# A change to a kernel

A Trainium2 kernel in Tile. Each change is traced through the code before it is run; then its result is given, and at the end why.

## The inputs

From the reference program:

~~~python
D_MODEL = 1024
BATCH = 1
SEQ = 256
DEPTH = 2
HEAD_DIM = 64
N_RET_HEADS = 6
N_ATTN_HEADS = 6
N_GMLP_GROUPS = 4
GMLP_GROUP_DIM = 64
RET_WIDTH = N_RET_HEADS * HEAD_DIM
ATTN_WIDTH = N_ATTN_HEADS * HEAD_DIM
GMLP_WIDTH = N_GMLP_GROUPS * GMLP_GROUP_DIM
MIX_WIDTH = RET_WIDTH + ATTN_WIDTH + GMLP_WIDTH
IN_PROJ_WIDTH = 4 * RET_WIDTH + 3 * ATTN_WIDTH + 2 * GMLP_WIDTH
RET_CHUNK = 128
GMLP_CHUNK = 128
DILATED_PATTERNS = ((128, 1), (512, 4), (2048, 16))
ROPE_THETA = 10000.0
FFN_HIDDEN = ((8 * D_MODEL + 3 * 256 - 1) // (3 * 256)) * 256
EPS = 1e-6
DEPTH_2 = 1
GRID_W = 64
CTX_LEN = 256
SSD_EXPAND = 2
D_INNER = SSD_EXPAND * D_MODEL
SSD_HEADDIM = 64
SSD_HEADS = D_INNER // SSD_HEADDIM
SSD_GROUPS = 4
SSD_STATE = 128
SSD_CONV = 5
SSD_CHUNK = 128
D_BC = SSD_GROUPS * SSD_STATE
D_XBC = D_INNER + 2 * D_BC
POOL_WINDOWS = (2, 4, 8, 16)
POOL_WIDTH = D_MODEL
POOL_GROUPS = len(POOL_WINDOWS)
POOL_GROUP_DIM = POOL_WIDTH // POOL_GROUPS
MOE_GROUPS = 4
def setup_inputs(seed=0):
    out = dict(first_inputs(seed))
    for name, value in second_inputs(seed + 1).items():
        if name != "x":
            out[name + "_2"] = value
    return out
def setup_inputs(seed=0):
    import zlib
    import numpy as np
    out = dict(_drawn_inputs(seed))
    spreads = {}
    factors = {'ctx_2': 8.0,
     'c_ctx_2': 8.0,
     'b_gate_2': 6.802,
     'conv_b_2': 57.187,
     'd_skip_2': 64.0,
     'ssd_norm_g_2': 5.235,
     'ln2_b_2': 2.971,
     'b_router_group_2': 20.561,
     'b_router_expert_2': 8.0}
    for name, (base, spread) in spreads.items():
        noise = np.random.default_rng([zlib.crc32(name.encode()), seed]).standard_normal(out[name].shape)
        drawn = base * np.exp(spread * noise) if base else spread * noise
        out[name] = __import__('jax').numpy.asarray(drawn.astype(out[name].dtype))
    for name, factor in factors.items():
        out[name] = (out[name] * factor).astype(out[name].dtype)
    return out
~~~

## The kernel

This version passes the check below. Parts that the changes do not touch are left out, as marked.

~~~python
import math
from contextlib import ExitStack
import numpy as np
import concourse.bass as bass
import concourse.tile as tile
from concourse import mybir
F32 = mybir.dt.float32
F32R = mybir.dt.float32r
I32 = mybir.dt.int32
AF = mybir.ActivationFunctionType
OP = mybir.AluOpType
AX = mybir.AxisListType
PSUM = bass.MemoryType.PSUM
P = 128
S = 256
# ... lines 16 to 23 left out
ALPHA = 2.0 ** 0.25
# ... lines 25 to 46 left out
V_CB = 160
# ... lines 48 to 68 left out
def consts():
# ... lines 70 to 76 left out
    t = np.arange(S)[:, None]
    s = np.arange(S)[None, :]
# ... lines 79 to 87 left out
    for h in range(NH):
        g = 1.0 - 2.0 ** (-5.0 - h)
        d = np.arange(S)[None, :] - p[:, None]
        dm[:, h] = np.where(d >= 0, g ** np.maximum(d, 0), 0.0) * 0.125
    pm = np.zeros((S, 4, S), np.float64)
    r, q = np.arange(S) // 64, np.arange(S) % 64
    for g, k in enumerate((2, 4, 8, 16)):
# ... lines 95 to 99 left out
        pm[:, g, :] = (w - np.eye(S)).T
    return {
        "cst": c,
        "dmask": np.concatenate([dm.reshape(P, NH * 256), ab], 1).astype(np.float32),
        "pmat": np.ascontiguousarray(pm.reshape(2, P, 4, S).transpose(1, 0, 2, 3)).reshape(P, 2048).astype(np.float32),
    }
def prep(inputs):
# ... lines 107 to 116 left out
    za = np.stack([np.stack([kpn(w_in[l][:, c:c + 384], 4, 384)[0] for _, c in Z_CHUNKS]) for l in range(DEPTH)])
# ... lines 118 to 139 left out
    o["vr"] = np.ascontiguousarray(wr.reshape(8, P, 36).transpose(1, 0, 2)).reshape(P, 288)
    o["ctxT"] = np.ascontiguousarray(a["ctx_2"][0].T.reshape(8, P, S).transpose(1, 0, 2)).reshape(P, 2048)
# ... lines 142 to 163 left out
Z_INDEX = {n: i for i, (n, _) in enumerate(Z_CHUNKS)}
class Task:
    def __init__(self, gen):
        self.gen, self.due, self.after, self.done = gen, 0.0, None, False
# ... lines 168 to 177 left out
class Emit:
    def __init__(self, ctx, tc, A, out):
# ... lines 180 to 185 left out
        self.per = ec(tc.tile_pool(name="per", bufs=1))
# ... lines 187 to 194 left out
        self.pr = ec(tc.tile_pool(name="pr", bufs=1))
        self.mw = ec(tc.tile_pool(name="mw", bufs=1))
# ... lines 197 to 199 left out
        per, pr = self.per, self.pr
        self.x = [per.tile([P, D], F32, name=f"x{t}") for t in range(2)]
        self.cp = per.tile([P, C_N - C_ID], F32, name="cp")
        self.ident, self.io64, self.io8 = (self.cp[:, a - C_ID:b - C_ID]
# ... lines 204 to 215 left out
        self.vr = pr.tile([P, 288], F32, name="vr")
# ... lines 217 to 251 left out
    def mm(self, out, l, r, start=True, stop=True, cost=1.0):
        self.nc.tensor.matmul(out, l, r, start=start, stop=stop)
        n = 1
        for v in out.shape[1:]:
            n *= v
        self.clk += cost * max(n, 64) * (1 if r.dtype == F32R else 4) / 2400.0
    def tr(self, out, src, ident=None):
        self.nc.tensor.transpose(out, src, self.ident if ident is None else ident)
        self.clk += 0.21
    def mm3(self, ps, lh, ll, rh, rl, first, last):
        self.mm(ps, lh, rh, first, False)
        self.mm(ps, lh, rl, False, False)
        self.mm(ps, ll, rh, False, last)
# ... lines 265 to 284 left out
    def pump(self):
# ... lines 286 to 289 left out
        while self.nsp < NSPL:
# ... lines 291 to 305 left out
            self.nc.scalar.activation(hi, s, AF.Copy)
# ... lines 307 to 337 left out
    def ps(self, pool):
        self.n += 1
        return pool.tile([P, 512], F32, tag=pool.name, name=f"{pool.name}{self.n}_{self.ph}")
    def pA(self):
        return self.ps(self.pa)
    def pB(self):
        return self.ps(self.pb)
    def pT(self):
        return self.ps(self.pt)
    def a4(self, name, dt=F32):
        self.n += 1
        return self.ar.tile([P, 1024], dt, tag="a4", name=f"{name}_{self.n}")
    def b4(self, name):
        self.n += 1
        return self.ar2.tile([P, 1024], F32, tag="b4", name=f"{name}_{self.n}")
    def m(self, n=512, dt=F32):
        self.n += 1
        return self.mp.tile([P, 512], dt, tag="m", name=f"m_{self.n}")[:, :n]
# ... lines 356 to 359 left out
    def quarter(self, name, dt=F32R):
        return self.a4(name, dt).rearrange("p (k s) -> p k s", k=4)
    def pair(self, name):
        return Pair([self.quarter(name + "h"), self.quarter(name + "h")],
                    [self.quarter(name + "l"), self.quarter(name + "l")])
    def split(self, src, hi, lo):
        self.nc.scalar.activation(hi, src, AF.Copy)
        self.nc.vector.tensor_tensor(lo, src, hi.bitcast(F32), op=OP.subtract)
    def rstd(self, out, ssq, scale, eps, n):
        self.nc.vector.tensor_scalar(out, ssq, scale, eps, op0=OP.mult, op1=OP.add)
# ... lines 370 to 379 left out
    def natural(self, X, ps, key, n, kh, first, last):
        for i in range(2):
            hi, lo = self.half(key, i)
            for t in range(2):
                sl = slice(t * P, (t + 1) * P)
                for k in range(2):
                    kk = 4 * kh + 2 * i + k
                    c = slice(k * n, (k + 1) * n)
                    self.mm3(ps[t], X.h(kk)[:, sl], X.l(kk)[:, sl], hi[:, c], lo[:, c],
                             first and i == 0 and k == 0, last and i == 1 and k == 1)
            self.done()
    def natural_last(self, X, ps, key, n, kh):
        w = [self.half(key, i) for i in range(2)]
        for t in range(2):
            sl = slice(t * P, (t + 1) * P)
            for k in range(4):
                hi, lo = w[k // 2]
                c = slice((k % 2) * n, (k % 2 + 1) * n)
                self.mm3(ps[t], X.h(4 * kh + k)[:, sl], X.l(4 * kh + k)[:, sl], hi[:, c], lo[:, c], False, k == 3)
        self.done(2)
    def columns(self, ps, key, i, xs):
        hi, lo = self.half(key, i)
        n = len(xs)
        for k, (xh, xl) in enumerate(xs):
            c = slice(k * P, (k + 1) * P)
            self.mm3(ps, hi[:, c], lo[:, c], xh, xl, k == 0, k == n - 1)
        self.done()
    def transposes(self, src, k0):
        ps = self.pT()
        for k in range(2):
            for t in range(2):
                self.tr(ps[:, k * 256 + t * P:k * 256 + (t + 1) * P], src[t][:, (k0 + k) * P:(k0 + k + 1) * P])
        return ps.rearrange("p (k s) -> p k s", k=2)
    def scaled_split(self, ps, X, o, g):
        c = [self.vec[:, g + i:g + i + 1] for i in range(2)]
        for i in range(2):
            self.nc.scalar.activation(X.h(o + i), ps[:, i], AF.Copy, scale=c[i])
        for i in range(2):
            self.nc.vector.scalar_tensor_tensor(X.l(o + i), ps[:, i], c[i], X.h(o + i).bitcast(F32), op0=OP.mult, op1=OP.subtract)
    def transpose_scaled(self, src, X, gcol, k0=0, k1=8, dst0=None):
        d = k0 if dst0 is None else dst0
        for k in range(k0, k1, 2):
            ps = self.transposes(src, k)
            self.scaled_split(ps, X, d + k - k0, gcol + k)
            yield 0.8
    def make_plan(self):
# ... lines 426 to 438 left out
        for l in range(DEPTH):
            u = 0
            for nm in Z_ORDER:
                for kh in range(2):
                    if nm == "gg":
                        w(("z", l, nm, kh), A["wzb"][l, kh])
                    else:
                        w(("z", l, nm, kh), A["wza"][l, Z_INDEX[nm], kh], 1536)
# ... lines 447 to 491 left out
    def rope_tables(self):
        nc, per = self.nc, self.pr
# ... lines 494 to 514 left out
        for off, i in ((math.pi / 2, 0), (0.0, 1)):
# ... lines 516 to 524 left out
            for j in range(2):
                nc.scalar.activation(self.cs[:, :, i, j, :], v, AF.Sin, scale=-1.0 if j == 0 and i == 1 else 1.0)
    def post_add(self, ps, g):
# ... lines 528 to 531 left out
        for n in range(2):
            sl = slice(n * 512, (n + 1) * 512)
# ... lines 534 to 538 left out
    def gain_row(self, row):
        g = self.a4("gain")
        self.nc.gpsimd.dma_start(g, self.A["rows"][row:row + 1, :].partition_broadcast(P))
        return g
    def ffn_norm(self, l, hx):
# ... lines 544 to 547 left out
        xn = [self.a4("xn"), self.a4("xn")]
# ... lines 549 to 551 left out
        yield from self.transpose_scaled(xn, hx, V_GFFN + 8 * l)
    def z_norm(self, l, hx):
        nc = self.nc
        yield from self.transpose_scaled(self.x, hx, V_GMIX + 8 * l)
# ... lines 556 to 564 left out
    def rope(self, ps, dst):
# ... lines 566 to 576 left out
        for p0, np_ in ((0, 2), (2, 1)):
            pt = self.pT()
            for p in range(np_):
                for t in range(2):
                    self.tr(pt[:, p * 256 + t * P:p * 256 + (t + 1) * P], rot[t][:, (p0 + p) * P:(p0 + p + 1) * P])
            nc.scalar.activation(dst[:, p0:p0 + np_, :], pt[:, :np_ * 256].rearrange("p (a s) -> p a s", a=np_), AF.Copy)
            yield 0.8
    def group_norm(self, dst, src, t, ng, wait):
        nc = self.nc
        m, r = self.small(t, ng), self.small(t, ng)
        sv = self.a4("sq")[:, :t * ng * 64].rearrange("p (t g d) -> p t g d", t=t, g=ng)
# ... lines 588 to 596 left out
    def weigh(self, py, j, sT, v, h):
        hs = slice(h * 64, (h + 1) * 64)
        self.mm(py[:, 0, j, :], sT[:, 0:128], v[:, 0, hs])
        self.mm(py[:, 1, j, :], sT[:, 128:256], v[:, 0, hs], True, False)
        self.mm(py[:, 1, j, :], sT[:, 256:384], v[:, 1, hs], False, True)
    def heads_bank(self):
        return self.pA().rearrange("p (t j d) -> p t j d", t=2, d=64)
    def retention(self, qT, kT, vv, tv, ry):
        nc = self.nc
        def scores(p):
            sp = [self.pB(), self.pB()]
            for a, e, k in ((0, 256, 0), (256, 384, 1)):
                for i in range(2):
                    b = 64 * i
                    self.mm(sp[i][:, a:e], kT[b:b + 64, p, k * P:(k + 1) * P], qT[b:b + 64, p, k * P:256], cost=0.5)
# ... lines 612 to 624 left out
        py = None
        for p in range(3):
# ... lines 627 to 633 left out
            if p > 0:
                h0, nh = (0, 4) if p == 1 else (4, 2)
                for t in range(2):
                    nc.scalar.activation(ry[:, t, h0:h0 + nh, :], py[:, t, 0:nh, :], AF.Copy)
        yield 1.0
        yield from self.group_norm(ry, ry, 2, NH, (1.0, 1.5))
    def attention(self, qT, kT, v, tv, Y):
        nc = self.nc
        mx, den = self.small(2, NH), self.small(2, NH)
        def scores(p):
            sp = [self.pB(), self.pB()]
            for a, e, q in ((0, 128, 0), (128, 384, 1)):
                for i in range(2):
                    b = 64 * i
                    self.mm(sp[i][:, a:e], qT[b:b + 64, p, q * P:(q + 1) * P], kT[b:b + 64, p, 0:e - a], cost=0.5)
            cur = []
            for i in range(2):
                h = 2 * p + i
                s = self.m(384)
                for t, a, e in ((0, 0, 128), (1, 128, 384)):
                    nc.vector.tensor_tensor_reduce(out=s[:, a:e], in0=sp[i][:, a:e], in1=self.ab[:, a:e],
                                                   scale=0.125, scalar=-3e38, op0=OP.add, op1=OP.max,
# ... lines 656 to 659 left out
        def exps(cur):
            for s, h in cur:
                for t, a, e in ((0, 0, 128), (1, 128, 384)):
                    nc.scalar.activation(s[:, a:e], s[:, a:e], AF.Exp, bias=mx[:, t, h:h + 1],
# ... lines 664 to 667 left out
        def turn(s):
            tp = self.pT()
            for i in range(3):
                self.tr(tp[:, i * P:(i + 1) * P], s[:, i * P:(i + 1) * P])
            pT = self.m(384)
            nc.vector.tensor_copy(pT, tp[:, :384])
            return pT
        cur = scores(0)
        yield 1.2
        py = None
        for p in range(3):
# ... lines 679 to 691 left out
            for pT, h in pts:
                self.weigh(py, h % 4, pT, v, h)
            cur = nxt
            if p > 0:
                h0, nh = (0, 4) if p == 1 else (4, 2)
                for t in range(2):
                    nc.vector.tensor_tensor(Y[t][:, Y_ATT + h0 * 64:Y_ATT + (h0 + nh) * 64].rearrange("p (h d) -> p h d", h=nh),
                                            py[:, t, 0:nh, :], den[:, t, h0:h0 + nh, None].to_broadcast([P, nh, 64]), op=OP.mult)
            yield 0.5
    def gmlp(self, l, ps, Y):
# ... lines 702 to 705 left out
        for t in range(2):
            nc.scalar.activation(gv[:, t].rearrange("p g d -> p (g d)"), ps[t][:, 256:512], AF.Gelu_apprx_tanh,
                                 scale=self.rs[:, t:t + 1])
            nc.scalar.activation(u[:, t, :], ps[t][:, 0:256], AF.Gelu_apprx_tanh, scale=self.rs[:, t:t + 1])
# ... lines 710 to 712 left out
        pm = self.pT()
        for g in range(4):
            self.mm(pm[:, g * 128:(g + 1) * 128], self.wsT[:, (l * 4 + g) * P:(l * 4 + g + 1) * P],
# ... lines 716 to 724 left out
    def layer(self, l):
        nc = self.nc
        self.ph = "z%d" % l
        hx = self.hx
        Y = [self.a4("Y"), self.a4("Y")]
# ... lines 730 to 733 left out
        def y_front():
            yield ta
            yield tg
            yx.hi.append(self.quarter("yh"))
            yx.lo.append(self.quarter("yl"))
            for k0 in (0, 2):
                ps = self.transposes(Y, k0)
                self.split(ps, *yx.two(k0))
                yield 0.5
        def y_back():
            yield tr
# ... lines 745 to 748 left out
            yx.hi.append(self.quarter("yh"))
            yx.lo.append(self.quarter("yl"))
            for k0 in (4, 6):
                ps = self.transposes(Y, k0)
                self.split(ps, *yx.two(k0))
                yield 0.5
        for nm in Z_ORDER:
            n = 512 if nm == "gg" else 384
            ps = [self.pA()[:, :n], self.pA()[:, :n]]
            for kh in range(2):
                self.natural(hx, ps, ("z", l, nm, kh), n, kh, kh == 0, kh == 1)
# ... lines 760 to 762 left out
            if nm[1] in "qk":
                qk[nm] = self.a4(nm)[:, :768].rearrange("p (a s) -> p a s", a=3)
                tq[nm] = self.spawn(self.rope(ps, qk[nm]))
            elif nm[1] == "v":
                vv[nm] = self.a4(nm)[:, :768].rearrange("p (t d) -> p t d", t=2)
                for t in range(2):
                    nc.scalar.activation(vv[nm][:, t, :], ps[t], AF.Copy, scale=self.rs[:, t:t + 1])
            elif nm == "gg":
                tg = self.spawn(self.gmlp(l, ps, Y))
            else:
                srg, th = [self.m(384), self.m(384)], [self.m(384), self.m(384)]
                for t in range(2):
                    nc.scalar.activation(th[t], ps[t], AF.Tanh, scale=self.rsh[:, t:t + 1])
                    nc.scalar.activation(srg[t], ps[t], AF.Copy, scale=self.rsh[:, t:t + 1])
                for t in range(2):
                    nc.vector.scalar_tensor_tensor(srg[t], th[t], 1.0, srg[t], op0=OP.add, op1=OP.mult)
            if nm == "av":
# ... lines 780 to 783 left out
            if nm == "rk":
                ry = self.a4("ry")[:, :768].rearrange("p (t h d) -> p t h d", t=2, h=NH)
# ... lines 786 to 790 left out
                tr = self.spawn(ret())
            if nm == "rv":
# ... lines 793 to 798 left out
        po = [[None] * 2 for _ in range(2)]
        for n in range(2):
            for t in range(2):
                po[t][n] = self.pA()
            self.natural(yx, [po[0][n], po[1][n]], ("wo", l, n, 0), 512, 0, True, False)
        self.join(tb)
        self.natural(yx, [po[0][0], po[1][0]], ("wo", l, 0, 1), 512, 1, False, True)
        self.natural_last(yx, [po[0][1], po[1][1]], ("wo", l, 1, 1), 512, 1)
# ... lines 807 to 810 left out
        hx = self.pair("h")
        def chain():
            yield from self.post_add(po, g)
            yield from self.ffn_norm(l, hx)
# ... lines 815 to 818 left out
        pf = [[self.pA() for _ in range(2)] for _ in range(2)]
        def down(jj, last=False):
# ... lines 821 to 823 left out
            for a in range(2):
                if not last:
                    w = {a: self.half(key, a)}
                for b in range(2):
                    t, kt = (a, b) if last else (b, a)
                    sl = slice(t * P, (t + 1) * P)
                    (fh, fl), (wh, wl), k = fs[2 * jj + kt], w[kt], 2 * jj + kt
                    for n in range(2):
                        c = slice(n * 512, (n + 1) * 512)
# ... lines 833 to 839 left out
        xs = [(hx.h(k), hx.l(k)) for k in range(8)]
        for j in range(NJ):
            pg, pu = self.pB()[:, :256], self.pB()[:, :256]
            self.columns(pg, ("wgu", l, j), 0, xs)
            f = self.m()
            nc.scalar.activation(f[:, 0:256], pg, AF.Tanh, scale=0.5)
# ... lines 846 to 857 left out
    def start(self):
        nc, A = self.nc, self.A
        self.hx = self.pair("h")
        self.ada_start()
        self.join(self.spawn(self.transpose_scaled(self.x, self.hx, V_GMIX)))
# ... lines 863 to 873 left out
        nc.scalar.dma_start(self.vr, A["vr"])
# ... lines 875 to 882 left out
    def first_block(self):
        for l in range(DEPTH):
            pf, g = self.layer(l)
            self.hx = self.pair("h")
            def chain():
                yield from self.post_add(pf, g)
                if l + 1 < DEPTH:
                    yield from self.z_norm(l + 1, self.hx)
                else:
                    yield from self.mix_input(self.hx)
# ... lines 893 to 897 left out
    def ada_start(self):
        nc, A, per = self.nc, self.A, self.pr
# ... lines 900 to 903 left out
        for i in range(2):
            c = self.vec[:, V_C + 8 * i:V_C + 8 * i + 8]
            nc.scalar.activation(th, c, AF.Tanh, scale=0.5)
# ... lines 907 to 915 left out
    def ada_step(self):
# ... lines 917 to 919 left out
        ps = self.pT()
        for j in range(4):
            self.mm(ps[32 * j:32 * j + 32, :], self.csil[:, k, :], raw[:, j * 512:(j + 1) * 512], cost=0.25)
        self.raw_done()
        nc.vector.tensor_tensor(self.modrow, self.modrow, ps, op=OP.add)
# ... lines 925 to 938 left out
    def mod_columns(self, modrow):
        nc = self.nc
        yield 1.5
        for t in range(4):
            pt = self.pT()
            self.tr(pt[:, :P], modrow[:, t * P:(t + 1) * P])
# ... lines 945 to 948 left out
    def dt_a(self, X, raw, dt, a):
        nc = self.nc
        ps = self.pT()
        for t in range(2):
            sl = slice(t * P, (t + 1) * P)
            for k in range(8):
                for i, h in enumerate((X.h(k), X.l(k))):
                    self.mm(ps[:, t * 64:(t + 1) * 64], h[:, sl].bitcast(F32), raw[:, k * 64:(k + 1) * 64],
# ... lines 957 to 965 left out
        nc.scalar.activation(e, e, AF.Exp, scale=-1.0)
# ... lines 967 to 977 left out
    def conv_start(self, ps, ct):
        b = self.m()
        self.nc.scalar.activation(b[:, 0:256], ps, AF.Copy)
        self.nc.scalar.activation(b[:, 256:512], ps, AF.Identity, scale=self.vec[:, V_CW + ct * 5 + 2:V_CW + ct * 5 + 3],
                                  bias=self.vec[:, V_CB + ct:V_CB + ct + 1])
        return b
    def conv_rest(self, b, ct, dst=None, wait=YC):
        nc = self.nc
        u, acc = b[:, 0:256], b[:, 256:512]
        for k in (0, 1, 3, 4):
            d = k - 2
            o0, o1 = max(0, -d), S - max(0, d)
# ... lines 990 to 994 left out
        nc.vector.scalar_tensor_tensor(acc if dst is None else dst, u, 1.0, acc, op0=OP.add, op1=OP.mult)
# ... lines 996 to 1005 left out
    def ctx_prep(self):
# ... lines 1007 to 1028 left out
        ps = self.pT()
        for t in range(2):
            o = ps[:, t * 64:t * 64 + 32]
            self.mm(o, self.cst[:, C_SF:C_SF + P], a[:, t, 0:32], True, t == 1)
            if t == 0:
                self.mm(o, self.ones, a[:, 1, 0:32], False, True)
            o = ps[:, t * 64 + 32:t * 64 + 64]
            self.mm(o, self.cst[:, C_SB:C_SB + P], a[:, t, 32:64], True, t == 0)
            if t == 1:
                self.mm(o, self.ones, a[:, 0, 32:64], False, True)
        nc.scalar.activation(self.cwt, ps[:, :128].rearrange("p (t h) -> p t h", t=2), AF.Exp)
        nc.vector.tensor_tensor(self.cwt, self.cwt, dt, op=OP.mult)
    def ctx_unit(self, u):
        for i in range(2):
            ps = self.pB()[:, :256]
            self.columns(ps, ("cx", u), i, self.cxs)
            self.cq.append((2 * u + i, self.conv_start(ps, 2 * u + i)))
    def ctx_rows(self):
        nc = self.nc
        while sum(self.cn.values()) < 20:
# ... lines 1049 to 1053 left out
            pt = self.pT()
            for t in range(2):
                self.tr(pt[:, t * P:(t + 1) * P], xT[:, t * P:(t + 1) * P])
            pv = pt[:, :256].rearrange("p (t c) -> p t c", t=2)
            if ct >= 16:
                nc.scalar.activation(self.cbn[:, :, ct - 16, :], pv, AF.Copy)
            else:
# ... lines 1061 to 1066 left out
                st = self.pT()
                for t in range(2):
                    self.mm(st[:, :256], self.cbn[:, t, ct // 4, :], xw[:, t].rearrange("p d h e -> p (d h e)"), t == 0, t == 1)
                so = self.m(256)
                nc.scalar.activation(so, st[:, :256], AF.Copy)
# ... lines 1072 to 1074 left out
    def mix_input(self, hx):
        nc = self.nc
        mT = self.modT[:, 0].rearrange("p j t -> p (j t)")
        for k0 in range(0, 8, 2):
            ps = self.transposes(self.x, k0)
            tv = self.m().rearrange("p (k s) -> p k s", k=2)
            for k in range(2):
                o = k0 + k
                nc.vector.tensor_scalar(tv[:, k, :], ps[:, k, :], mT[:, 8 + o:9 + o], mT[:, o:o + 1], op0=OP.mult, op1=OP.add)
            self.split(tv, *hx.two(k0))
            yield 1.0
    def ssd_prep(self):
        nc, cst = self.nc, self.cst
        tl = self.a4("ssd")
# ... lines 1089 to 1091 left out
        yield from self.dt_a(self.hx, self.raw("vdt"), dt, a)
        yield 9.0
        ps = self.pT()
        for c in range(2):
            self.mm(ps[:, c * 64:c * 64 + 32], cst[:, C_UF:C_UF + P], a[:, c, 0:32])
            self.mm(ps[:, c * 64 + 32:c * 64 + 64], cst[:, C_UB:C_UB + P], a[:, c, 32:64])
        self.mm(ps[:, 128:160], cst[:, C_SF:C_SF + P], a[:, 0, 0:32])
        self.mm(ps[:, 160:192], cst[:, C_SB:C_SB + P], a[:, 1, 32:64])
        self.mm(ps[:, 192:224], self.ones, a[:, 0, 0:32])
        self.mm(ps[:, 224:256], self.ones, a[:, 1, 32:64])
# ... lines 1102 to 1104 left out
    def ssd(self, g, tx):
# ... lines 1106 to 1119 left out
        s0 = self.a4("s0").rearrange("p (d x) -> p d x", d=2)
# ... lines 1121 to 1123 left out
        def decays(i):
            c, q = divmod(i, 2)
            L[i] = [m(), m()]
            for d, mk in enumerate((C_UF, C_UB)):
# ... lines 1128 to 1133 left out
        ps = self.pT()
        for t in range(2):
            self.tr(ps[:, t * P:(t + 1) * P], BT[:, g, t * P:(t + 1) * P])
        for c in range(2):
            cs = slice(c * P, (c + 1) * P)
            self.mm(ps[:, 256 + c * P:256 + (c + 1) * P], BT[:, g, cs], CT[:, g, cs])
        bc = self.a4("bncb")
        bn = bc[:, 0:256].rearrange("p (t n) -> p t n", t=2)
        cb = bc[:, 256:768].rearrange("p (c i n) -> p c i n", c=2, i=2)
        nc.scalar.activation(bc[:, 0:256], ps[:, 0:256], AF.Copy)
        for i, o in enumerate((C_UF, C_UB)):
# ... lines 1145 to 1152 left out
        s1 = self.a4("s1").rearrange("p (d x) -> p d x", d=2)
        xt = [m(), m()]
        for d in range(2):
            o = 128 + 32 * d + h0
            nc.gpsimd.tensor_tensor(v8(xt[d]), v8(xs[:, d]), hb(ex[:, o:o + 8]), op=OP.mult)
        E, M = {}, {}
        def seg(i):
            pl = self.pB()
            for d, stn in enumerate((C_SF, C_SB)):
                self.mm(pl, cst[:, stn:stn + P], L[i][d], d == 0, d == 1)
            del L[i]
            E[i] = m()
            nc.scalar.activation(E[i], pl, AF.Exp)
# ... lines 1166 to 1171 left out
        def heads(i, py):
            c, q = divmod(i, 2)
            for h in range(4):
                hs = slice((4 * q + h) * 64, (4 * q + h + 1) * 64)
                for j in range(2):
                    self.mm(py[:, hs], M[i][j][:, h * P:(h + 1) * P], xd[j][:, c * 512 + hs.start:c * 512 + hs.stop], j == 0, j == 1)
            del M[i]
        def cross(c, d):
            cs = slice(c * P, (c + 1) * P)
            po = self.pA()
            self.mm(po, CT[:, g, cs], (s0 if c == d else s1)[:, d])
            tmp = m()
            o = c * 64 + d * 32 + h0
            nc.vector.tensor_tensor(v8(tmp), v8(po), hb(ex[:, o:o + 8]), op=OP.mult)
# ... lines 1186 to 1201 left out
        py = self.pA()
# ... lines 1203 to 1207 left out
        for d in range(2):
            pst = self.pA()
            self.mm(pst, bn[:, d, :], xt[d])
# ... lines 1211 to 1221 left out
        py = self.pA()
# ... lines 1223 to 1237 left out
    def mix(self):
        nc, A, m = self.nc, self.A, self.m
        hx = self.hx
        xs8 = [(hx.h(k), hx.l(k)) for k in range(8)]
# ... lines 1242 to 1248 left out
        def xbc(u):
            for i in range(2):
                ct = 2 * u + i
                ps = self.pB()[:, :256]
                self.columns(ps, ("vb" if u >= 8 else "vx", u), i, xs8)
                def rows(ct, b):
# ... lines 1255 to 1259 left out
                    pt = self.pT()
                    for t in range(2):
                        self.tr(pt[:, t * P:(t + 1) * P], xT[:, t * P:(t + 1) * P])
                    nc.scalar.activation(self.xs[ct // 4][:, :, (ct % 4) * P:(ct % 4 + 1) * P],
                                         pt[:, :256].rearrange("p (t c) -> p t c", t=2), AF.Copy)
                tx[ct] = self.spawn(rows(ct, self.conv_start(ps, ct)))
        def xs_group(g):
            self.ph = "xs"
            self.xs[g] = self.a4("xs").rearrange("p (t d) -> p t d", t=2)
            for u in (2 * g, 2 * g + 1):
                xbc(u)
        def z_group(g):
            self.ph = "zz"
            pz = [self.pA(), self.pA()]
            for kh in range(2):
                self.natural(hx, pz, ("vz", g, kh), 512, kh, kh == 0, kh == 1)
            yz = self.a4("yz")
            self.yz[g] = [yz[:, t * 512:(t + 1) * 512] for t in range(2)]
            def gate():
                for t in range(2):
                    nc.scalar.activation(self.yz[g][t], pz[t], AF.Tanh, scale=0.5)
# ... lines 1281 to 1296 left out
        for n in range(2):
            pu = [self.pA(), self.pA()]
            for kh in range(2):
                self.natural(hx, pu, ("vu", n, kh), 512, kh, kh == 0, kh == 1)
            us[n] = self.a4("u").rearrange("p (t d) -> p t d", t=2)
            for t in range(2):
                nc.scalar.activation(us[n][:, t, :], pu[t], AF.Copy)
# ... lines 1304 to 1307 left out
        def pooled(g):
            fr = ph[g] = self.m(dt=F32R), self.m(dt=F32R)
            pp = self.pT()
            for cc in range(2):
                for s in range(2):
                    o = (g % 2) * 256 + cc * P
                    self.mm(pp[:, cc * S:(cc + 1) * S], us[g // 2][:, s, o:o + P], pm[:, s, g, :], s == 0, s == 1)
            self.split(pp, fr[0], fr[1])
        def pool_out(g, w):
            pp = self.pA()
            for i in range(2):
                for k in range(2):
                    c = slice(((2 * g + k) % 4) * 256 + i * P, ((2 * g + k) % 4) * 256 + (i + 1) * P)
                    self.mm3(pp[:, i * S:(i + 1) * S], w[0][:, c], w[1][:, c], ph[g][0][:, k * S:(k + 1) * S],
                             ph[g][1][:, k * S:(k + 1) * S], k == 0, k == 1)
# ... lines 1323 to 1329 left out
        sga, pb = ([self.b4(n).rearrange("p (k s) -> p k s", k=4) for _ in range(2)] for n in ("sga", "pb"))
        ya = Pair([], [])
        R = self.pr.tile([P, S], F32, name="R")
        def ya_steps():
            for g in range(4):
                yield self.tssd[g]
                yield 1.0
                ya.hi.append(self.quarter("ah"))
                ya.lo.append(self.quarter("al"))
# ... lines 1339 to 1345 left out
            dg = m(S)
            for t in range(2):
                nc.vector.tensor_scalar(dg[:, t * P:(t + 1) * P], self.ident, s1[:, t:t + 1], None, op0=OP.mult)
            yield 6.0
            ps = self.pT()
            self.mm(ps[:, :S], self.ones, dg)
            nc.scalar.activation(R, ps[:, :S], AF.Copy)
# ... lines 1353 to 1357 left out
        for j in range(8):
            sl = [sga[j // 4][:, j % 4, :], pb[j // 4][:, j % 4, :]]
            for g in range(2):
                pg = self.pB()[:, :S]
                self.columns(pg, ("vg", j), g, xs8)
                b = V_BG + 8 * g + j
                nc.scalar.activation(sl[g], pg, AF.Tanh, scale=0.5, bias=self.vec[:, b:b + 1])
# ... lines 1365 to 1371 left out
            if j in VBB_AT:
                for i in range(2):
                    jj = 2 * VBB_AT.index(j) + i
                    pr = self.pB()[:, :S]
# ... lines 1376 to 1382 left out
        for j in range(8):
            if j in BR_A:
                self.prefetch()
            pr = self.pB()[:, :S]
            for i in range(2):
                hi, lo = self.half(("vba", j), i)
                for k in range(8):
                    kk = 8 * i + k
                    c = slice(k * P, (k + 1) * P)
                    self.mm3(pr, hi[:, c], lo[:, c], ya.h(kk), ya.l(kk), kk == 0, kk == 15)
# ... lines 1393 to 1397 left out
            nc.scalar.activation(mx.h(j), s, AF.Copy, scale=0.5)
# ... lines 1399 to 1401 left out
        self.ln1 = self.b4("lng"), self.b4("lnb")
        for i in range(2):
            nc.gpsimd.dma_start(self.ln1[i], self.A["rows"][4 + i:5 + i, :].partition_broadcast(P))
        ax, po = {}, [[self.pA() for _ in range(2)] for _ in range(2)]
        for t in range(2):
            for n in range(2):
                xv = self.x[t][:, n * 512:(n + 1) * 512]
                hi, lo = ax[t, n] = self.m(dt=F32R), self.m(dt=F32R)
                nc.scalar.activation(hi, xv, AF.Copy, scale=ALPHA)
                nc.vector.scalar_tensor_tensor(lo, xv, ALPHA, hi.bitcast(F32), op0=OP.mult, op1=OP.subtract)
        idr = self.m(P, F32R)
        nc.scalar.activation(idr, self.ident, AF.Copy)
        for n in range(2):
            self.natural(mx, [po[0][n], po[1][n]], ("vo", n, 0), 512, 0, True, False)
        for t in range(2):
            for n in range(2):
                for v in ax[t, n]:
                    self.mm(po[t][n], idr, v, False, False)
        w = [self.half(("vo", n, 1), i) for n in range(2) for i in range(2)]
        for t in range(2):
            sl = slice(t * P, (t + 1) * P)
            for n in range(2):
                for k in range(4):
                    hi, lo = w[2 * n + k // 2]
                    c = slice((k % 2) * 512, (k % 2 + 1) * 512)
                    self.mm3(po[t][n], mx.h(4 + k)[:, sl], mx.l(4 + k)[:, sl], hi[:, c], lo[:, c], False, k == 3)
        self.done(4)
        self.prefetch(NSPL)
        return po
    def expert_columns(self):
        nc, vr = self.nc, self.vr
        md = self.m(P)
        for i, (r, j) in enumerate(((2, 0), (1, 2))):
            nc.gpsimd.dma_start(md[8 * i:8 * i + 8], self.md_dram[r, j:j + 2, :].rearrange("j (k p) -> (j k) p", p=P))
        yield 8.0
        pt = self.pT()
        self.tr(pt[:, :16], md[0:16], self.ident[0:16, 0:16])
# ... lines 1439 to 1447 left out
        pt = self.pT()
        for k in range(8):
            self.mm(pt[:, :36], bb[k // 4][:, (k % 4) * P:(k % 4 + 1) * P], vr[:, k * 36:(k + 1) * 36], k == 0, k == 7)
        b = self.rsm[:, R_BR:R_BR + 36]
        nc.vector.tensor_tensor(b, b, pt[:, :36], op=OP.add)
        v3 = vr.rearrange("p (k e) -> p k e", e=36)
        nc.vector.tensor_tensor(v3, v3, self.G2[:, :, None].to_broadcast([P, 8, 36]), op=OP.mult)
        self.sbr, self.onr = (self.pr.tile([P, P], F32R, name=n) for n in ("sbr", "onr"))
        nc.scalar.activation(self.sbr, self.cst[:, C_SB:C_SB + P], AF.Copy)
        nc.scalar.activation(self.onr, self.ones, AF.Copy)
    def rsqrt_stats(self, src, neg=True):
        nc = self.nc
        st, mv, nm = self.small(2, 6), self.small(2), self.small(1)
        for n in range(2):
            nc.vector.bn_stats(st[:, n, :], src[n])
        nc.vector.bn_aggr(mv, st)
        m, r = mv[:, 0:1], mv[:, 1:2]
        nc.vector.tensor_scalar(r, r, EPS2, None, op0=OP.add)
        if neg:
            nc.vector.tensor_scalar(m, m, -1.0, None, op0=OP.mult)
        nc.gpsimd.tensor_tensor(r, r, self.neg_half[:, 0:1], op=OP.pow)
        if not neg:
            return m, r
        nc.gpsimd.tensor_tensor(nm, m, r, op=OP.mult)
        return nm, r
    def expert_input(self, po):
        nc = self.nc
# ... lines 1475 to 1500 stand in the diff
        self.prefetch(RING_B)
        self.route(pl)
    def route(self, ps):
        nc, m = self.nc, self.m
        tt, stt, red = nc.vector.tensor_tensor, nc.vector.scalar_tensor_tensor, nc.vector.tensor_reduce
        p3 = ps[:, :72].rearrange("p (t e) -> p t e", t=2)
        br = self.rsm[:, None, R_BR:R_BR + 36]
        gl, el = self.small(2, 4), m(64)
        tt(el.rearrange("p (t e) -> p t e", t=2), p3[:, :, 4:36], br[:, :, 4:36].to_broadcast([P, 2, 32]), op=OP.add)
        tt(gl, p3[:, :, 0:4], br[:, :, 0:4].to_broadcast([P, 2, 4]), op=OP.add)
        el = el.rearrange("p (r e) -> p r e", e=8)
        v = [self.small(8), self.small(8)]
        o = [m(64).rearrange("p (r e) -> p r e", e=8) for _ in range(2)]
        c, b = m(64).rearrange("p (r e) -> p r e", e=8), self.small(8)
        io = self.io8[:, None, :].to_broadcast([P, 8, 8])
        gmx, cg, bg, og = self.small(2), self.small(2, 4), self.small(2), self.small(2, 4)
        io4 = self.io8[:, None, 0:4].to_broadcast([P, 2, 4])
        group = [lambda: red(gmx, gl, axis=AX.X, op=OP.max),
                 lambda: tt(cg, gl, gmx[:, :, None].to_broadcast([P, 2, 4]), op=OP.is_equal),
                 lambda: stt(cg, cg, -64.0, io4, op0=OP.mult, op1=OP.add),
                 lambda: red(bg, cg, axis=AX.X, op=OP.min),
                 lambda: tt(og, cg, bg[:, :, None].to_broadcast([P, 2, 4]), op=OP.is_equal)]
        for i in range(2):
            bc = [x[:, :, None].to_broadcast([P, 8, 8]) for x in (v[i], b)]
            for f in (lambda: red(v[i], el, axis=AX.X, op=OP.max),
                      lambda: tt(c, el, bc[0], op=OP.is_equal),
                      lambda: stt(c, c, -64.0, io, op0=OP.mult, op1=OP.add),
                      lambda: red(b, c, axis=AX.X, op=OP.min),
                      lambda: tt(o[i], c, bc[1], op=OP.is_equal)):
                f()
                if group:
                    group.pop(0)()
            if i == 0:
                stt(el, o[0], -3e38, el, op0=OP.mult, op1=OP.add)
        G, posm = (self.mw.tile([P, 2, 32], F32, name=n) for n in ("G", "posm"))
        A_ = self.mw.tile([P, 2, 32], F32R, name="Asg")
        r8 = [t.rearrange("p t (g e) -> p (t g) e", e=8) for t in (G, A_)]
        ogb = og.rearrange("p t g -> p (t g)")[:, :, None].to_broadcast([P, 8, 8])
        tt(c, o[0], o[1], op=OP.add)
        tt(r8[1], c, ogb, op=OP.mult)
        nc.vector.tensor_scalar(posm, A_.bitcast(F32), -1e6, 1e6, op0=OP.mult, op1=OP.add)
        ps = self.pT()
        self.mm(ps[:, 0:32], self.sbr, A_[:, 0])
        self.mm(ps[:, 32:64], self.sbr, A_[:, 1], True, False)
        self.mm(ps[:, 32:64], self.onr, A_[:, 0], False, True)
        pn = self.pB()
        self.mm(pn[:, 0:32], self.onr, A_[:, 0], True, False)
# ... lines 1548 to 1554 stand in the diff
        tt(d8, v[1].rearrange("p (t g) -> p t g", t=2), v[0].rearrange("p (t g) -> p t g", t=2), op=OP.subtract)
        tt(d8, d8, og, op=OP.mult)
        red(w2, d8, axis=AX.X, op=OP.add)
        nc.scalar.activation(w2, w2, AF.Exp)
        red(pg, ge, axis=AX.X, op=OP.add)
        nc.vector.tensor_scalar(w1, w2, 1.0, None, op0=OP.add)
        tt(w1, w1, pg, op=OP.mult)
        nc.vector.reciprocal(w1, w1)
        tt(w2, w2, w1, op=OP.mult)
        for oi, w in zip(o, (w1, w2)):
            ww = self.small(2, 4)
            tt(ww, og, w[:, :, None].to_broadcast([P, 2, 4]), op=OP.mult)
            tt(oi, oi, ww.rearrange("p t g -> p (t g)")[:, :, None].to_broadcast([P, 8, 8]), op=OP.mult)
        tt(r8[0], o[0], o[1], op=OP.add)
        mx = self.small(1)
# ... lines 1570 to 1581 stand in the diff
        self.rr = 0
        self.moe_plan = [(nm, e, hf) for e0 in range(0, NE, 2)
                         for nms in (("weg", "weu"), ("wed",)) for hf in range(2) for nm in nms for e in (e0, e0 + 1)]
        self.im = 0
        self.moe_q = []
    def prefetch(self, n=1):
        for _ in range(n):
            nm, e, hf = self.moe_plan[self.im]
            self.im += 1
            self.moe_q.append(self.fetch(self.A[nm][e, hf]))
    def weights(self):
        if not self.moe_q:
            self.prefetch()
        return self.moe_q.pop(0)
    def fetch(self, src):
        self.n += 1
        pools = self.ring[self.rr % len(self.ring)]
        self.rr += 1
        if len(pools) == 1:
            w = self.rawp.tile([P, 2048], F32, tag="raw", name=f"w_{self.n}")
            self.nc.sync.dma_start(w, src)
            return [w[:, k * 512:(k + 1) * 512] for k in range(4)]
        r = []
        for i, (pool, tag) in enumerate(pools):
            w = pool.tile([P, 1024], F32, tag=tag, name=f"w_{self.n}_{i}")
            self.nc.sync.dma_start(w, src[:, i * 1024:(i + 1) * 1024])
            r += [w[:, :512], w[:, 512:]]
        return r
    def slots_input(self):
        t = [self.b4("xg").rearrange("p (k s) -> p k s", k=4) for _ in range(2)]
        return lambda k: t[k // 4][:, k % 4, :]
    def channels(self, dst, src, k):
        g, b = self.G2[:, k:k + 1], self.B2[:, k:k + 1]
        if k // 2 % 2:
            self.nc.vector.tensor_scalar(dst, src, g, b, op0=OP.mult, op1=OP.add)
        else:
            self.nc.scalar.activation(dst, src, AF.Identity, scale=g, bias=b)
# ... lines 1619 to 1625 stand in the diff
                    py = self.pA()
                    sl = slice(n * 512, (n + 1) * 512)
                    for i in range(2):
                        nc.tensor.matmul(py, QT[:, t * P:(t + 1) * P], ye[n][i], start=i == 0, stop=i == 1)
# ... lines 1630 to 1650 stand in the diff
                QT = m(S, F32R)
                pq = self.pT()
                for t in range(2):
                    nc.tensor.transpose(pq[:, t * P:(t + 1) * P], Q[:, t, qs].bitcast(F32), self.ident)
                nc.scalar.activation(QT, pq[:, :S], AF.Copy)
                pgs = self.pT()
                for t in range(2):
                    nc.tensor.matmul(pgs[:, 0:2], Q[:, t, qs].bitcast(F32), G[:, t, e0:e0 + 2], start=t == 0, stop=t == 1)
                gs = self.small(1)
                for i in range(2):
                    nc.scalar.activation(gs[64 * i:64 * i + 64], pgs[64 * i:64 * i + 64, i:i + 1], AF.Copy)
                pg, pu = self.pB(), self.pB()
                for hf in range(2):
                    for nm, pp in (("weg", pg), ("weu", pu)):
                        w = [self.weights() for i in range(2)]
                        for k in range(4):
                            kk = 4 * hf + k
                            for i in range(2):
                                nc.tensor.matmul(pp[64 * i:64 * i + 64, :], xg(kk)[:, pr * P + 64 * i:pr * P + 64 * i + 64],
                                                 w[i][k], start=kk == 0, stop=kk == 7)
                wd = [[self.weights() for i in range(2)] for hf in range(2)]
# ... lines 1672 to 1678 left out
                pt = self.pT()
                for k in range(4):
                    nc.tensor.transpose(pt[:, k * P:(k + 1) * P], f[:, k * P:(k + 1) * P], self.ident)
                fT = m()
                nc.scalar.activation(fT, pt, AF.Copy)
# ... lines 1684 to 1698 left out
        for t in range(2):
            m_, r = self.rsqrt_stats([self.x[t][:, n * 512:(n + 1) * 512] for n in range(2)], False)
            for n in range(2):
                c = slice(n * 512, (n + 1) * 512)
# ... lines 1703 to 1706 left out
    def overflow(self):
        nc, A, tc, m = self.nc, self.A, self.tc, self.m
        nh, nl, G, posm, mxc = self.nh, self.nl, self.G, self.posm, self.mxc
        n = nc.values_load(mxc[0:1, 0:1], min_val=0, max_val=S)
        io = self.io64
        for r in range(1, S // CAP):
            with tc.If(n > CAP * r):
                ev = self.mw.tile([P, 1], F32, name=f"ev{r}")
                nc.vector.memset(ev, -1.0)
                with tc.For_i(0, NE, 1) as e:
# ... lines 1717 to 1722 left out
                    Q = m(P).rearrange("p (t s) -> p t s", t=2)
                    for t in range(2):
                        for src, dst in ((posm, pc), (G, gc)):
# ... lines 1726 to 1728 left out
                        nc.vector.tensor_scalar(Q[:, t], io, float(CAP * r), pc[:, t:t + 1], op0=OP.add, op1=OP.is_equal)
                    xg = self.slots_input()
                    ps = self.pT()
                    for k in range(8):
                        kb = slice(k * P, (k + 1) * P)
                        for i, (hx, t) in enumerate(((nh, 0), (nl, 0), (nh, 1), (nl, 1))):
                            nc.tensor.matmul(ps[:, k * 64:(k + 1) * 64], hx[t][:, kb].bitcast(F32), Q[:, t], start=i == 0, stop=i == 3)
                    for k in range(8):
                        self.channels(xg(k)[:, 0:64], ps[:, k * 64:(k + 1) * 64], k)
                    QT = m(S)
                    pq = self.pT()
                    for t in range(2):
                        nc.tensor.transpose(pq[0:64, t * P:(t + 1) * P], Q[:, t], self.ident)
                    nc.vector.tensor_copy(QT[0:64], pq[0:64, :S])
                    pgs = self.pT()
                    for t in range(2):
                        nc.tensor.matmul(pgs[0:64, 0:1], Q[:, t], gc[:, t:t + 1], start=t == 0, stop=t == 1)
                    gs = self.small(1)
                    nc.vector.tensor_copy(gs[0:64], pgs[0:64, 0:1])
                    pg, pu = self.pB(), self.pB()
                    for nm, pp in (("weg", pg), ("weu", pu)):
                        for hf in range(2):
                            w = self.fetch(A[nm][bass.ds(e, 1), hf].rearrange("a p n -> p (a n)"))
                            for k in range(4):
                                kk = 4 * hf + k
                                nc.tensor.matmul(pp[0:64, :], xg(kk)[:, 0:64], w[k],
                                                 start=kk == 0, stop=kk == 7)
# ... lines 1756 to 1758 left out
                    pt = self.pT()
                    for k in range(4):
                        nc.tensor.transpose(pt[:, k * 64:(k + 1) * 64], f[0:64, k * P:(k + 1) * P], self.ident[0:64, 0:64])
                    fT = m(S)
                    nc.vector.tensor_copy(fT, pt[:, :S])
                    pd = [self.pA(), self.pA()]
                    for hf in range(2):
                        w = self.fetch(A["wed"][bass.ds(e, 1), hf].rearrange("a p n -> p (a n)"))
                        for k in range(2):
                            kk = 2 * hf + k
                            for j in range(2):
                                nc.tensor.matmul(pd[j][0:64, :], fT[:, kk * 64:(kk + 1) * 64],
                                                 w[2 * k + j], start=kk == 0, stop=kk == 3)
                    for j in range(2):
                        sl = slice(j * 512, (j + 1) * 512)
# ... lines 1774 to 1789 left out
def kernel(**inputs):
# ... lines 1791 to 1798 left out
    out = nc.dram_tensor("out_0_dram", (S, D), F32, kind="ExternalOutput").ap()
# ... lines 1800 to 1802 left out
    return r.results[0]["out_0_dram"].reshape(1, S, D)
~~~

## The check

Each version is built for the chip and then run in the instruction-level simulator with its race detector on. The run must end, and the outputs must be finite and agree with the reference within bounds. A version can fail by a data race, a semaphore race, a deadlock, NaN or inf, wrong values, a read of memory that it has not written, or a refusal by the build. The simulator fills memory that was never written with NaN and refuses most reads of bytes that still belong to an earlier tile. Tile gives a tile its slot at its first write; tiles of one tag take their slots in the order in which the code first writes them, while other ready work may be reordered; a deadlock over slots is found when the kernel is built. The race detector takes semaphore waits and drains, with what follows from them, as order. Queue order serves between TensorE's matmuls and transposes, except in the row-tile case below; on another engine it does not order a compute instruction's write after an earlier compute instruction's read, whatever the distance. It also counts as data races, when nothing orders them, two engines on one PSUM bank and 32-partition quadrant, reads included; two matmuls from different row tiles of one tiling mode into one bank and quadrant; and two Pool instructions in which different Q7 cores both read or both write the same 16 partitions, the cores being counted from each operand's start partition. A wait on an engine's compute instruction covers its earlier compute instructions. Most reads of SBUF or PSUM bytes last written under another tensor's name are refused, padding included.

## Change 1, to the kernel above

~~~diff
--- before.py
+++ after.py
@@ -1475,26 +1475,35 @@
         self.ph = "pre"
         self.gm = self.b4("gm2")
         self.mod_row(self.gm, 5 * D)
-        yT = [self.a4("yT").rearrange("p (k s) -> p k s", k=8) for _ in range(2)]
+        yT = [self.quarter("yT", F32) for _ in range(2)]
         self.nh, self.nl = ([self.a4(n, F32R) for _ in range(2)] for n in ("yh", "yl"))
         x = self.x
         c = [slice(n * 512, (n + 1) * 512) for n in range(2)]
         sc = [self.rsqrt_stats(po[t]) for t in range(2)]
-        pl = self.pB()
-        def router(t, k0, k1):
-            for k in range(k0, k1):
-                self.mm(pl[:, t * 36:(t + 1) * 36], yT[t][:, k, :], self.vr[:, k * 36:(k + 1) * 36], k == 0, k == 7)
+        def by_channel(t, q):
+            ps = self.pT()
+            for k in range(4):
+                self.tr(ps[:, k * P:(k + 1) * P], x[t][:, (4 * q + k) * P:(4 * q + k + 1) * P])
+            nc.scalar.activation(yT[q][:, :, t * P:(t + 1) * P], ps.rearrange("p (k s) -> p k s", k=4), AF.Copy)
         for t in range(2):
             nm, r = sc[t]
-            for n in range(2):
-                nc.scalar.activation(x[t][:, c[n]], po[t][n], AF.Identity, scale=r, bias=nm)
+            nc.scalar.activation(x[t][:, c[0]], po[t][0], AF.Identity, scale=r, bias=nm)
+            nc.vector.tensor_scalar(x[t][:, c[1]], po[t][1], r, nm, op0=OP.mult, op1=OP.add)
             for q in range(2):
-                ps = self.pT()
-                for k in range(4):
-                    self.tr(ps[:, k * P:(k + 1) * P], x[t][:, (4 * q + k) * P:(4 * q + k + 1) * P])
-                nc.scalar.activation(yT[t][:, 4 * q:4 * q + 4, :], ps.rearrange("p (k s) -> p k s", k=4), AF.Copy)
-            router(0, 4 * t, 4 * t + 4)
-        router(1, 0, 8)
+                by_channel(t, q)
+        pl = self.pB()[:, :S]
+        for k in range(4):
+            for i in range(2):
+                kk = 2 * k + i
+                self.mm(pl[64 * i:64 * i + 36], self.vr[:, kk * 36:(kk + 1) * 36], yT[kk // 4][:, kk % 4, :], k == 0, k == 3, cost=0.5)
+        lT = self.m(S)
+        for i in range(2):
+            nc.vector.tensor_copy(lT[64 * i:64 * i + 36], pl[64 * i:64 * i + 36])
+        pl = self.pB()
+        for t in range(2):
+            for i in range(2):
+                b = slice(64 * i, 64 * i + 36)
+                self.mm(pl[:, t * 36:(t + 1) * 36], lT[b, t * P:(t + 1) * P], self.ident[b, b], i == 0, i == 1)
         for t in range(2):
             nc.scalar.activation(self.nh[t], x[t], AF.Copy)
             nc.gpsimd.tensor_tensor(self.nl[t], x[t], self.nh[t].bitcast(F32), op=OP.subtract)
@@ -1548,7 +1557,8 @@
         self.mm(pn[:, 0:32], self.onr, A_[:, 1], False, True)
         tt(posm, posm, ps[:, :64].rearrange("p (t e) -> p t e", t=2), op=OP.add)
         self.G, self.posm = G, posm
-        self.Q0 = self.slots(0)
+        Q = self.slots(0)
+        self.first = Q, self.gather(Q)
         ge, pg, w1, w2, d8 = self.small(2, 4), self.small(2), self.small(2), self.small(2), self.small(2, 4)
         tt(ge, gl, gmx[:, :, None].to_broadcast([P, 2, 4]), op=OP.subtract)
         nc.scalar.activation(ge, ge, AF.Exp)
@@ -1570,12 +1580,26 @@
         red(mx, pn[:, 0:32], axis=AX.X, op=OP.max)
         self.mxc = self.mw.tile([P, 1], I32, name="mxc")
         nc.vector.tensor_copy(self.mxc, mx)
+        for x in self.x:
+            stt(x, x, ALPHA, self.ln1[0], op0=OP.mult, op1=OP.mult)
+            stt(x, self.ln1[1], ALPHA, x, op0=OP.mult, op1=OP.add)
     def slots(self, q):
         Q = self.m(dt=F32R).rearrange("p (t s) -> p t s", t=2)
         for t in range(2):
             self.nc.vector.tensor_tensor(Q[:, t].rearrange("p (e s) -> p e s", e=4), self.io64[:, None, :].to_broadcast([P, 4, 64]),
                                          self.posm[:, t, 4 * q:4 * q + 4, None].to_broadcast([P, 4, 64]), op=OP.is_equal)
         return Q
+    def gather(self, Q):
+        xg = self.slots_input()
+        for k0 in range(0, 8, 2):
+            ps = self.pT()
+            for k in range(2):
+                kb = slice((k0 + k) * P, (k0 + k + 1) * P)
+                for i, (y, t) in enumerate(((self.nh, 0), (self.nl, 0), (self.nh, 1), (self.nl, 1))):
+                    self.nc.tensor.matmul(ps[:, k * S:(k + 1) * S], y[t][:, kb], Q[:, t], start=i == 0, stop=i == 3)
+            for k in range(2):
+                self.channels(xg(k0 + k), ps[:, k * S:(k + 1) * S], k0 + k)
+        return xg
     def start_experts(self):
         a, hl = (self.ar, "a4"), ((self.hip, "hi"), (self.lop, "lo"))
         self.ring = [(a, a)] * RING_A + [(self.rawp,)] * RING + [hl] * NSPL + [(a, a)] * RING_B
@@ -1619,7 +1643,7 @@
     def moe(self):
         nc, A, m = self.nc, self.A, self.m
         self.ph = "moe"
-        nh, nl, G = self.nh, self.nl, self.G
+        G = self.G
         def scatter(QT, ye):
             for t in range(2):
                 for n in range(2):
@@ -1630,21 +1654,11 @@
                     nc.vector.tensor_tensor(self.x[t][:, sl], self.x[t][:, sl], py, op=OP.add)
         late = None
         for q in range(8):
-            Q = self.Q0 if q == 0 else self.slots(q)
-            xg = self.slots_input()
-            for k0 in range(0, 8, 2):
-                ps = self.pT()
-                for k in range(2):
-                    o = slice(k * S, (k + 1) * S)
-                    kb = slice((k0 + k) * P, (k0 + k + 1) * P)
-                    for i, (hx, t) in enumerate(((nh, 0), (nl, 0), (nh, 1), (nl, 1))):
-                        nc.tensor.matmul(ps[:, o], hx[t][:, kb], Q[:, t], start=i == 0, stop=i == 3)
-                for k in range(2):
-                    self.channels(xg(k0 + k), ps[:, k * S:(k + 1) * S], k0 + k)
             if q == 0:
-                for xt in self.x:
-                    nc.vector.scalar_tensor_tensor(xt, xt, ALPHA, self.ln1[0], op0=OP.mult, op1=OP.mult)
-                    nc.vector.scalar_tensor_tensor(xt, self.ln1[1], ALPHA, xt, op0=OP.mult, op1=OP.add)
+                Q, xg = self.first
+            else:
+                Q = self.slots(q)
+                xg = self.gather(Q)
             for pr in range(2):
                 e0 = 4 * q + 2 * pr
                 qs = slice(pr * P, (pr + 1) * P)
~~~

### Trace

1. The diff, hunk by hunk.
- Hunk 1, `expert_input`: `yT` becomes two `quarter` tiles (tag "a4", [P,4,256] F32). The second half of each `x[t]` moves from ScalarE to VectorE. `router` is replaced by column-tiled matmuls into `pl[64*i:64*i+36]` (one pB bank), a copy to `lT` (tag "m"), and matmuls against `self.ident[b, b]` into a new pB bank.
- Hunk 2, `route`: `self.slots(0)` now feeds `self.gather(Q)` at once; that allocates two "b4" tiles and four pT banks.
- Hunk 3: the ALPHA/ln1 update of `self.x` moves to the end of `route`; the new method `gather` holds the loop taken from `moe`.
- Hunks 4 and 5, `moe`: `nh, nl` are no longer unpacked; q == 0 takes `self.first`, and other trips call `slots` and `gather`.

2. `yT` indexing. `by_channel(t, q)` transposes channel blocks 4q..4q+3 of `x[t]` into a 512-column bank and writes `yT[q][:, :, t*128:(t+1)*128]`. For t=0, q=0 that is blocks 0–3, tokens 0–127; the last call, t=1, q=1, is blocks 4–7, tokens 128–255. The reader takes `yT[kk // 4][:, kk % 4, :]`, so kk=5 reads `yT[1]`, block 1, all 256 tokens. All were written under that name. Each tile is still 1024 floats under "a4", and there are still two.

3. The VectorE half of `x`. `tensor_scalar(x[t][:, c[1]], po[t][1], r, nm, mult, add)` has one PSUM tensor and two [P,1] F32 scalars. This is legal, and it equals Identity with scale=r, bias=nm. `po[t][0]` and `po[t][1]` come from separate `pA()` calls, so ScalarE and VectorE read different banks. The transposes for q=1 read the VectorE half; Tile tracks that dependency.

4. First router product. Is the stationary/moving swap right? `self.vr[:, kk*36:(kk+1)*36]` is [128,36], and `yT[...]` is [128,256]; the output is 36 partitions by 256 columns, 1 KiB, within one bank. For k=0, i=0 takes kk=0 and i=1 takes kk=1; for k=3 they are kk=6 and 7. So even blocks are summed at partitions 0–35 and odd blocks at 64–99.

5. Do those two interleaved groups clear each other's bits? The Trainium skill's PSUM page says that `first_mm` clears the bank over only the 32-partition quadrants written. Partitions 0–35 are quadrants 0 and 1; 64–99 are quadrants 2 and 3. They are disjoint. Both contract over all 128 partitions, so their row position is the same and only the column tile differs. No conflict here.

6. The copy to `lT`. It reads `pl[64*i:64*i+36]` and writes `lT[64*i:64*i+36]`, all 256 columns, once for each i. Later reads use `b = slice(64*i, 64*i+36)`, which is 0–35 and 64–99. Partitions 36–63 and 100–127, never written, are never read. F32 throughout, starts 0 and 64, both legal.

7. Second router product: `self.mm(pl[:, t*36:(t+1)*36], lT[b, t*P:(t+1)*P], self.ident[b, b], i == 0, i == 1)`. Values first: lhsT is [36,128] and rhs is the 36×36 diagonal block, so the result is `lT` transposed, and the sum over i joins the even and odd channel blocks. The layout is the [P, 2×36] that `p3 = ps[:, :72]` expects. Arithmetically it closes.

8. Where do these matmuls sit in the array? Four are issued:
- t=0, i=0: operands at partitions 0–35, out 0–127, columns 0–35.
- t=0, i=1: operands at partitions 64–99, same output.
- t=1, i=0: partitions 0–35, columns 36–71.
- t=1, i=1: partitions 64–99, columns 36–71.
The TensorE page says the row of the tile position comes from where `lhsT`/`rhs` start in SBUF. A contraction of 36 needs two 32-row strips, so i=0 is row tile 0 and i=1 is row tile 64, of the same 64-row mode. All four write every quadrant of the single bank behind `pl`.

9. Does anything order row tile 0's write before row tile 64's? i=0 depends on the first `tensor_copy` and i=1 on the second; these are VectorE results, and neither copy depends on any of the four matmuls. So a VectorE wait cannot imply that the previous matmul has finished. Between the matmuls stands only TensorE queue order. The check's queue-order rule excludes two matmuls from different row tiles of one tiling mode into one bank and quadrant, and the PSUM page says that different row tiles may not access the same bank at the same time and that software must synchronise them; measured runs raised a collision at four or more fp32 columns. Here there are 36. Accumulating onto one address does not help, since both partial sums go to the same bank at once.

10. Could Tile insert a wait? For two TensorE writes within one tensor Tile keeps queue order only, with row tiles in one bank as the stated exception. No `tc.add_manual_dep` or barrier is printed between them. `scores` in `retention` shows the other layout: its i=0 and i=1 operands start at 0 and 64 too, but go to separate banks `sp[0]` and `sp[1]`. The finding stands: an unordered pair in one bank and quadrant, on every pass through the code.

11. Hunk 2. `gather(Q)` reads `self.nh`, `self.nl` and Q; the first two are written in `expert_input` before `self.route(pl)`, and Q in `slots`, after `posm` received its add. `channels` uses `G2`/`B2`; `vr` is already scaled by `G2` in `expert_columns`, while the write of `B2` is in left-out lines. Two "b4" tiles are first written earlier than before, with `ln1` still live; in the old `moe` too, `xg` preceded the `ln1` reads. The fate of `gm` in between lies in left-out lines, so nothing is settled about it.

12. Hunk 3. `stt(x, x, ALPHA, ln1[0])` now runs at the end of `route`. The printed readers of normalised `x` (transposes, `nh`, `nl`) precede it, and the first `scatter` add comes later in `moe`. Values are unchanged. The gather's two groups per bank are sequential, k=0 finishing before k=1 starts, with full 128-row contraction.

13. Hunks 4 and 5. `Q, xg = self.first` is the same pair the loop used to build; q=1..7 call both methods. `G` is still bound. No index moves.

14. Weighing. Shapes, values and initialisation close; slot questions rest partly on unprinted lines. The certain fault is step 9: consecutive matmuls from row tiles 0 and 64 write one bank across the same quadrants with no semaphore between them. It is present on every schedule, and no earlier refusal by the build follows from the printed lines. The forecast is a data race reported at the second router product.

Verdict before the run: it fails with a data race (chance of passing: 5 in 100).

### Result

The version failed with a data race.

~~~text
PsumBankConflict: PSUM bank conflict (core 0): PE WRITE(pb1415_pre_11571) and the earlier PE WRITE(pb1415_pre_11571) both use PSUM bank 5, partitions 0-31, and nothing orders them: the earlier instruction is PE instruction #6945 and engine PE is only synchronized with PE instructions through #6944. PSUM collision: two Tensor Engine matmuls from different row tiles (stationary operands at SBUF partitions 0 and 64, tiling mode 64x128) write the same PSUM bank quadrant (partitions 0-127 and 0-127) without ordering. The PE array runs different row tiles of one tiling mode concurrently; on trn2 this is NRT error 1004 (PSUM_COLLISION) at 4 or more fp32 columns per matmul and silently wrong sums at 1-2 columns.
Prior Instruction I-11572 :  PE Matmult wait:S[DVE_49]>=1279 out=[dt.float32@pb1415_pre_11571_set:[[512, 128], [1, 36]]] in=[dt.float32@cp_98_set:[[200, 36], [1, 36]], dt.float32@m_1414_11568_set:[[512, 36], [1, 128]]] start_tensor_calc=True stop_tensor_calc=False tile_size=(64, 128) tile_position=(0, 0) 
Current Instruction I-11573 :  PE Matmult wait:S[DVE_49]>=1280 out=[dt.float32@pb1415_pre_11571_set:[[512, 128], [1, 36]]] in=[dt.float32@cp_98_set+12864:[[200, 36], [1, 36]], dt.float32@m_1414_11568_set+32768:[[512, 36], [1, 128]]] start_tensor_calc=False stop_tensor_calc=True tile_size=(64, 128) tile_position=(64, 0) 
~~~

## Trying a fix

Steps 8 and 9 found this: I-11572 reads `lT` from partition 0, I-11573 from 64, and both write bank 5 of `pb1415_pre_11571`, ordered only through #6944. The repair needs one row tile: contract all 128 partitions, with unused `lT` rows zeroed.

~~~diff
--- before.py
+++ after.py
@@ -1498,4 +1498,5 @@
                 self.mm(pl[64 * i:64 * i + 36], self.vr[:, kk * 36:(kk + 1) * 36], yT[kk // 4][:, kk % 4, :], k == 0, k == 3, cost=0.5)
         lT = self.m(S)
+        nc.vector.memset(lT, 0.0)
         for i in range(2):
             nc.vector.tensor_copy(lT[64 * i:64 * i + 36], pl[64 * i:64 * i + 36])
@@ -1503,6 +1504,5 @@
         for t in range(2):
             for i in range(2):
-                b = slice(64 * i, 64 * i + 36)
-                self.mm(pl[:, t * 36:(t + 1) * 36], lT[b, t * P:(t + 1) * P], self.ident[b, b], i == 0, i == 1)
+                self.mm(pl[:, t * 36:(t + 1) * 36], lT[:, t * P:(t + 1) * P], self.ident[:, 64 * i:64 * i + 36], i == 0, i == 1)
         for t in range(2):
             nc.scalar.activation(self.nh[t], x[t], AF.Copy)
~~~

All four matmuls now start at partition 0 with a 128-row contraction, so queue order serves between them. Identity columns 0-35 and 64-99 select the same logits; the memset keeps partitions 36-63 and 100-127 finite, so the other products are zero. No tile is added. The memset may be scheduled before the first product ends, a small slot risk. The earlier "b4" use in `gather`, which the race hid, is the larger one, since that pool's count is unprinted. Chance of passing: 86 in 100.

The patched version passed the check.

The pass confirms that one row tile at partition 0 removes the unordered pair; the patched version was not run on a chip. The race did not hide a slot deadlock behind `gather`, as the try says: such a deadlock is found when the kernel is built, and the failing version had been built and was running. The patch cures the fault and keeps the column-tiled first product. It gives up the four 36-row contractions for 128-row ones and adds a `memset` before the copies. The printed code shows no other place to mend: `scores` already uses separate banks. One row tile is not the only repair, though the try says that it is needed: the rule also allows a separate bank for each row tile, with the two partial sums added afterwards.

## Why change 1 failed

The rule that decides the case is printed in the check: queue order serves between TensorE's matmuls and transposes, except between two matmuls from different row tiles of one tiling mode into one bank and quadrant. The Trainium skill's PSUM page agrees that different row tiles may not use one bank at once. Before the change, `router` contracted over all 128 partitions into its bank, so a single row position protected these lines. A chip would be harmed: the page measured a collision error at four or more fp32 columns, and there are 36 here.

The trace in hindsight. The trace's forecast was right, and steps 8 and 9 decided it. The message settles step 10's question whether Tile would insert a wait: it did not.

Step 11 left the life of `gm` and the write of `B2` open on left-out lines. The build of the failing version had already ruled out a slot deadlock over `gm`; its run stopped at the race and gave no verdict on the values that `gather` makes with `B2`. The patched version passed with that code unchanged, so in the check neither is a fault.

To carry over. When a matmul is split over the contraction into partition slices, as with `lT[b, ...]` starting at 0 and 64, check whether the pieces become different row tiles writing one PSUM bank and quadrant; accumulating into the same address does not order them.
